# A change to a kernel

A Trainium2 kernel in raw Bass. Each change is traced through the code before it is run; then its result is given, and at the end why.

## The inputs

From the reference program:

~~~python
D_MODEL = 1024
BATCH = 1
SEQ = 512
DEPTH = 2
EPS = 1e-6
CHUNK = 64
HEAD_DIM = 128
HG_HEADS = D_MODEL // 2 // HEAD_DIM
HG_DK = HEAD_DIM
HG_DV = HEAD_DIM
HG_W = HG_HEADS * HG_DK
RET_HEADS = D_MODEL // 2 // HEAD_DIM
RET_DK = HEAD_DIM
RET_DV = HEAD_DIM
RET_W = RET_HEADS * RET_DK
EVEN_SPLITS = (HG_W, HG_W, HG_HEADS * HG_DV, HG_HEADS * HG_DV,
               RET_W, RET_W, RET_HEADS * RET_DV, RET_HEADS * RET_DV)
EVEN_MIX_W = HG_HEADS * HG_DV + RET_HEADS * RET_DV
GLA_HEADS = 4
GLA_K_W = D_MODEL // 2
GLA_V_W = D_MODEL
GLA_DK = GLA_K_W // GLA_HEADS
GLA_DV = GLA_V_W // GLA_HEADS
GLA_RANK = 16
GLA_GATE_NORM = 16.0
ODD_SPLITS = (GLA_K_W, GLA_K_W, GLA_V_W, GLA_V_W, GLA_RANK)
N_EXPERTS = 16
N_GROUPS = 4
EXPERTS_PER_GROUP = N_EXPERTS // N_GROUPS
TOP_K = 2
D_EXPERT = D_MODEL // 2
ROPE_BASE = 10000.0
N_EVEN = (DEPTH + 1) // 2
N_ODD = DEPTH // 2
kernel_name = "hybrid_hgrn2_retnet_gla_grouped_moe_adaln"
_drawn_inputs = setup_inputs
def setup_inputs(seed: int = 0) -> dict:
    key = jax.random.key(seed)
    ks = jax.random.split(key, 24)
    nrm = jax.random.normal
    D = D_MODEL
    return {
        "x": nrm(ks[0], (BATCH, SEQ, D), jnp.float32),
        "c": nrm(ks[1], (BATCH, D), jnp.float32),
        "w_ada": nrm(ks[2], (DEPTH, D, 6 * D), jnp.float32) * (0.5 * D ** -0.5),
        "b_ada": nrm(ks[3], (DEPTH, 6 * D), jnp.float32) * 0.02,
        "norm_mix_w": 1.0 + 0.05 * nrm(ks[4], (DEPTH, D), jnp.float32),
        "norm_ffn_w": 1.0 + 0.05 * nrm(ks[5], (DEPTH, D), jnp.float32),
        "w_in_even": nrm(ks[6], (N_EVEN, D, sum(EVEN_SPLITS)), jnp.float32) * D ** -0.5,
        "hg_lb_logits": 0.1 * nrm(ks[7], (DEPTH + 1, HG_W), jnp.float32),
        "hg_norm_w": 1.0 + 0.05 * nrm(ks[8], (N_EVEN, HG_HEADS * HG_DV), jnp.float32),
        "ret_norm_w": 1.0 + 0.05 * nrm(ks[9], (N_EVEN, RET_HEADS * RET_DV), jnp.float32),
        "w_out_even": nrm(ks[10], (N_EVEN, EVEN_MIX_W, D), jnp.float32) * EVEN_MIX_W ** -0.5,
        "w_in_odd": nrm(ks[11], (N_ODD, D, sum(ODD_SPLITS)), jnp.float32) * D ** -0.5,
        "w_gla_a2": nrm(ks[12], (N_ODD, GLA_RANK, GLA_K_W), jnp.float32) * GLA_RANK ** -0.5,
        "b_gla_a2": 0.02 * nrm(ks[13], (N_ODD, GLA_K_W), jnp.float32),
        "gla_norm_w": 1.0 + 0.05 * nrm(ks[14], (N_ODD, GLA_V_W), jnp.float32),
        "w_out_odd": nrm(ks[15], (N_ODD, GLA_V_W, D), jnp.float32) * GLA_V_W ** -0.5,
        "w_router": nrm(ks[16], (D, N_EXPERTS), jnp.float32) * D ** -0.5,
        "b_router": 0.01 * nrm(ks[17], (N_EXPERTS,), jnp.float32),
        "w_gate": nrm(ks[18], (DEPTH, N_EXPERTS, D, D_EXPERT), jnp.float32) * D ** -0.5,
        "w_up": nrm(ks[19], (DEPTH, N_EXPERTS, D, D_EXPERT), jnp.float32) * D ** -0.5,
        "w_down": nrm(ks[20], (DEPTH, N_EXPERTS, D_EXPERT, D), jnp.float32) * D_EXPERT ** -0.5,
        "final_norm_w": 1.0 + 0.05 * nrm(ks[21], (D,), jnp.float32),
    }
def setup_inputs(seed=0):
    import zlib
    import numpy as np
    out = dict(_drawn_inputs(seed))
    spreads = {}
    factors = {'hg_lb_logits': 25.04, 'b_gla_a2': 8.0, 'gla_norm_w': 2.93}
    for name, (base, spread) in spreads.items():
        noise = np.random.default_rng([zlib.crc32(name.encode()), seed]).standard_normal(out[name].shape)
        drawn = base * np.exp(spread * noise) if base else spread * noise
        out[name] = __import__('jax').numpy.asarray(drawn.astype(out[name].dtype))
    for name, factor in factors.items():
        out[name] = (out[name] * factor).astype(out[name].dtype)
    return out
~~~

## The kernel

This version passes the check below. Parts that the changes do not touch are left out, as marked.

~~~python
from contextlib import ExitStack
import numpy as np
import concourse.bass as bass
from concourse import mybir
F32 = mybir.dt.float32
U32 = mybir.dt.uint32
U8 = mybir.dt.uint8
ALU = mybir.AluOpType
ACT = mybir.ActivationFunctionType
AX = mybir.AxisListType.X
P = 128
D = 1024
S = 512
DEPTH = 2
EPS = 1e-6
NT = S // P
KD = D // P
# ... lines 18 to 20 left out
E = 16
# ... lines 22 to 32 left out
CONST_WIDTHS = [("ident", 128), ("select", 24), ("eps", 1), ("ones", 128), ("tri", 128), ("scanmask", 512),
                ("cos", 512), ("sin", 512),
                ("gamrow", 4 * 128), ("decay", 4 * 128), ("kdecay", 4), ("tokid", 4), ("iota_e", 16),
# ... lines 36 to 41 left out
NFIRST = CONST_AT["eps"][1]
# ... lines 43 to 46 left out
def constants():
# ... lines 48 to 69 left out
    put("tokid", p[:, None] + P * np.arange(NT)[None, :])
# ... lines 71 to 74 left out
    put("eps", EPS)
    put("select", (np.arange(24) == 12)[None, :])
    s = p[:, None]
    tt = p[None, :]
# ... lines 79 to 82 left out
def core_slots(kinds):
# ... lines 84 to 86 left out
    for i, h in enumerate(heads):
        nxt = heads[i + 1] if i + 1 < len(heads) else None
        p = prep(heads[i + 2]) if i + 2 < len(heads) else []
        out.append([("C", *h)] + ([("A", *nxt)] if nxt else []))
        out.append(p[0:1] + ([("B", *nxt)] if nxt else []) + [("D", *h)] + ([("B2", *nxt)] if nxt else []) +
# ... lines 92 to 94 left out
    kind, what, h = step
# ... lines 96 to 102 left out
def schedule():
    phases = []
    for kinds, names, ada in ((("ret", "hg"), ("rq", "rk", "rv", "hi", "hf", "hq", "rg", "hg", "wo0", "wo1"), True),
                              (("gla",), ("gq", "gk", "gv0", "gv1", "gg0", "gg1", "wo0", "wo1"), False)):
        st = []
        nxt = [0]
        if ada:
# ... lines 110 to 121 stand in the diff
            for step in core.pop(0):
                st.append(step)
                done.add(step)
        for name in names:
            if name == "wo0":
                assert not core
                st.append(("gb", 0 if ada else 2))
            for g in range(4):
# ... lines 130 to 132 left out
                st.append(("proj", name, g))
                done.add((name, g))
                if name == "gq":
                    st += [[("low", 0)], [("lowz", 0), ("lowz", 1)], [("lowz", 2), ("lowz", 3)], []][g]
                if name == "wo0" and g == 0:
                    st.append(("gb", 1 if ada else 3))
                if core and all(n in done for step in core[0] for n in needs(step)):
                    pop()
                if ada and g == 2 and name == "wo1":
                    st += [("adacol", 2 * NADA - 2), ("adacol", 2 * NADA - 1), ("adaT", 2)]
                if ada and (g % 2 == 1 if name not in ("rq", "wo1") else g < 2):
                    a = nxt[0]
                    nxt[0] += 1
                    if a - 2 >= 4:
                        st.append(("adacol", a - 2))
                        if a - 2 == sum(ADA_GROUPS[:2]) - 1:
                            st.append(("adaT", 1))
                    if a < 2 * NADA:
                        st.append(("ada", a))
# ... lines 152 to 158 stand in the diff
                if name == names[-3] and g == 2:
                    while core:
                        pop()
# ... lines 162 to 168 stand in the diff
    seen = {}
    out = []
    for st in phases:
        ph = []
        for step in st:
            kind = step[0]
            ph.append((step, seen.get(kind, 0)))
            seen[kind] = seen.get(kind, 0) + 1
        out.append(ph)
# ... lines 178 to 189 left out
def ring_units(phases):
    out = []
    for layer, st in enumerate(phases):
        units = []
        for step in st:
            u = ("ada", step[1]) if step[0] == "ada" else ("w", step[1]) if step[0] == "proj" else None
            if u and u not in units:
                units.append(u)
        out.append(units)
# ... lines 199 to 202 left out
    def add(self, ins):
        ins.then_inc(self.sem, 1)
        self.n += 1
    def wait(self):
        self.eng.wait_ge(self.sem, self.n)
    def link(self, ins):
        self.add(ins)
        self.wait()
# ... lines 211 to 213 left out
def trunk(nc, x, c, w_ada, b_ada, norm_mix_w, norm_ffn_w, w_in_even, hg_lb_logits, hg_norm_w, ret_norm_w,
# ... lines 215 to 219 left out
    with ExitStack() as ctx:
# ... lines 221 to 224 left out
        def dram(name, shape, dt=F32):
            return nc.dram_tensor(name, shape, dt, kind="Internal").ap()
        ring = sb("ring", [P, 6, UNIT])
        X = sb("X", [P, NT, D])
        HT = sb("HT", [P, KD, S])
        OT = sb("OT", [P, KD, S])
# ... lines 231 to 237 left out
        AM = sb("AM", [P, 4, KD])
        WR = sb("WR", [P, KD, E])
        BR = sb("BR", [P, E])
        cact = sb("cact", [P, KD])
        lb = sb("lb", [P, 3, 4])
        lbs = sb("lbs", [P, 4, 4])
        stat = sb("stat", [P, 4, NT])
        smal = sb("smal", [P, 2, 4, NCH])
        PS = ctx.enter_context(nc.psum_tensor("PS", [P, 8, 512], F32))
        def K(name):
            a, b = CONST_AT[name]
            return C[:, a:b]
# ... lines 250 to 296 left out
        HOT = [mx(16).rearrange("p (i n) -> p i n", i=NT), mx(17).rearrange("p (i n) -> p i n", i=NT)]
        COUNT = mx(15)[:, 0:P]
# ... lines 299 to 305 left out
        RT = MX[:, 20 * 512:24 * 512].rearrange("p (n i e) -> p n i e", n=32, i=NT)
# ... lines 307 to 315 left out
        cur = sb("cur", [P, 2], U32)
# ... lines 317 to 323 left out
        rows_in = sem("rows_in")
# ... lines 325 to 350 left out
        hot_ready = sem("hot_ready")
        first_ids = sem("first_ids")
        first_rows = sem("first_rows")
# ... lines 354 to 356 left out
        hT_dve = sem("hT_dve")
# ... lines 358 to 397 left out
        for l in range(DEPTH):
# ... lines 399 to 401 left out
            m.append({n: sem(f"{n}{l}") for n in names})
# ... lines 403 to 414 left out
        def unit_source(layer, key):
# ... lines 416 to 420 left out
                col = int(name[2])
            else:
# ... lines 423 to 430 stand in the diff
                if key[0] == "ada" and step == ("ada", key[1]):
                    last = (ada_acc, n + 1) if n >= ADA_GROUPS[0] else (ada_col, n + 1)
# ... lines 433 to 437 left out
                  ("gateB", w_gate, D, 1, 3), ("upB", w_up, D, 1, 4), ("downB", w_down, DE, 1, 5)]
        @block.sync
# ... lines 440 to 452 stand in the diff
                            sp.wait_ge(x_tile, 2 * NT)
                            sp.dma_start(WT, w_in_odd[0, :, 6 * 512:6 * 512 + GLA_RANK].rearrange("(k p) n -> p k n", p=P)
                                         ).then_inc(tail_in, 16)
                            sp.dma_start(A2, w_gla_a2[0]).then_inc(tail_in, 16)
                    if n >= 4:
                        sp.wait_ge(*used_after(l, units[l][n - 4]))
                    elif l == 1:
# ... lines 460 to 463 left out
                        v = keep(sp, regs[8], v)
                        sp.wait_ge(s_, v)
                    s, _v = unit_slot(l, key)
                    sp.dma_start(slot[s], unit_source(l, key)).then_inc(unit_in[l][s], 16)
                for name, w, rows, b, s in EXPERT:
                    if s < 4:
                        n = [k for k in range(len(units[l])) if k % 4 == s][-1]
                        sp.wait_ge(*used_after(l, units[l][n]))
                    else:
                        sp.wait_ge(o_stored, LAST_CORE[l])
                        sp.wait_ge(ada_stored, len(ADA_GROUPS))
                    view = slot_down[s] if rows == DE else slot[s]
                    sp.dma_start(view, expert_rows(w, l, b, rows)).then_inc(m[l][name], 16)
                sp.wait_ge(ctrl_ready, l + 1)
                last_pair = sp.value_load(ctrl[0:1, 0:1], min_val=E // 2 - 1, max_val=(E + MAXOVER) // 2 - 1)
                odd = sp.value_load(ctrl[0:1, 1:2], min_val=0, max_val=1)
                odd_reg = sp.alloc_register(f"sp_odd{l}")
                sp.reg_mov(odd_reg, odd)
                if l == 1:
                    sp.wait_ge(gb_ready, 3)
                    sp.dma_start(FW, final_norm_w.rearrange("(o n) -> o n", o=1).to_broadcast([P, D])).then_inc(fw_in, 16)
                def weights(i0, b):
                    expert = sp.value_load(ctrl[0:1, bass.ds(i0 * 2 + (4 + b), 1)], min_val=0, max_val=E - 1)
                    vals = [keep(sp, regs[3 * b], i0 * 2 + (b + 1)), keep(sp, regs[3 * b + 1], i0 * 4 + (2 * b + 2))]
                    for (name, w, rows, _, s), (done, v) in zip(
# ... lines 489 to 491 left out
                        sp.wait_ge(done, v)
                        view = slot_down[s] if rows == DE else slot[s]
                        sp.dma_start(view, src).then_inc(m[l][name], 16)
                with sp.Fori(0, last_pair) as i0:
                    for b in range(2):
                        weights(i0, b)
                with sp.If_ne(odd_reg, 0):
                    weights(last_pair, 0)
        @block.gpsimd
        def _(pool):
# ... lines 502 to 509 left out
            for l in range(DEPTH):
                ml = m[l]
                pool.wait_ge(consts_in, 32)
                for b in range(2):
                    pool.dma_start(start_dram[l, b], K("tokid")[:, 0:1]
                                   ).then_inc(ml["y_storedA" if b == 0 else "y_storedB"], 16)
                def gather(b):
                    pool.indirect_dma_start(G[b], None, xn_dram[l],
# ... lines 518 to 526 stand in the diff
                for i in range(NT):
                    for k in range(2):
                        pool.indirect_dma_start(list_dram[l], bass.IndirectOffsetOnAxis(ap=places[:, k, i:i + 1], axis=0),
# ... lines 530 to 537 left out
                def one_list(i, b):
# ... lines 539 to 545 left out
                    nc.gpsimd.tensor_copy(cur[:, b:b + 1], lists[:, bass.ds(r_col, 1)]).then_inc(ml["cur_set"], 1)
                    pool.wait_ge(lists_in, 16 * (l + 1))
                    pool.wait_ge(ml["cur_set"], r_cur)
                    gather(b)
# ... lines 550 to 573 left out
        def _(act):
# ... lines 575 to 578 left out
            act.dma_start(rows1[0:96, :], rv(b_ada, P)).then_inc(rows_in, 16)
            act.dma_start(rows1[96:112, :], rv(norm_mix_w, P)).then_inc(rows_in, 16)
            act.dma_start(rows1[112:128, :], rv(norm_ffn_w, P)).then_inc(rows_in, 16)
            at_ = 0
            for t in (c, hg_lb_logits, hg_norm_w, ret_norm_w, b_gla_a2, gla_norm_w):
                r = t.shape[0] * t.shape[1] // P
                act.dma_start(rows2[at_:at_ + r, :], rv(t, P)).then_inc(rows_in, 16)
# ... lines 586 to 589 left out
            a(lb[:, :, :], lb[:, :, :], ACT.Exp).then_inc(lbexp_ready, 1)
            def row_norm(n, i):
# ... lines 592 to 595 left out
                me.link(a(JUNK, X[:, i, :], ACT.Square, accum_out=stat[:, 0, i:i + 1]))
                a(stat[:, 1, i:i + 1], stat[:, 0, i:i + 1], ACT.Sqrt, bias=K("eps"), scale=1.0 / D).then_inc(root_ready, 1)
            def to_hT(n, i):
                shift = (n // 2) * 48 + (n % 2) * 24
                if n % 2:
                    act.wait_ge(xn_ready, NT * n + i + 1)
# ... lines 602 to 609 stand in the diff
                act.wait_ge(gb_psum, n + 1)
                GB = GBM if n % 2 == 0 else GBE
                for half in range(2):
# ... lines 613 to 616 left out
            for l in range(DEPTH):
                for (kind, *arg), n in phases[l]:
                    if kind == "st":
                        row_norm(*arg)
                        if tuple(arg) == (0, NT - 1):
# ... lines 622 to 624 left out
                            act.dma_start(BR[:, :], b_router.rearrange("(o n) -> o n", o=1).to_broadcast([P, E])).then_inc(cols_in, 16)
                    elif kind == "ht":
# ... lines 627 to 636 left out
                    elif kind == "lowz":
                        act.wait_ge(low_biased, arg[0] + 1)
                        me.link(a(EB[0], EB[0], ACT.Abs))
                        me.link(a(EB[0], EB[0], ACT.Exp, scale=-1.0))
                        a(EB[0], EB[0], ACT.Ln, bias=1.0).then_inc(low_ln, 1)
                    elif kind == "proj":
                        name, g = arg
                        bank = PS[:, n % 2, :]
                        if name in ("rq", "rk"):
# ... lines 646 to 650 left out
                            me.add(a(dst[:, g, :], bank, ACT.Copy))
                            me.add(a(SW[64:128, :], bank[0:64, :], ACT.Copy))
                            a(SW[0:64, :], bank[64:128, :], ACT.Copy).then_inc(taken[n % 2], 1)
                        elif name in ("hf", "hq"):
                            act.wait_ge(proj_done, n + 1)
                            a((FH if name == "hf" else QH)[:, g, :], bank, ACT.Sigmoid).then_inc(taken[n % 2], 1)
                        elif name in GATES:
                            act.wait_ge(proj_done, n + 1)
                            a(bank, bank, ACT.Silu).then_inc(gate_silu, 1)
                        elif name in ("gq", "gk"):
                            act.wait_ge(proj_done, n + 1)
                            a((QG if name == "gq" else KG)[:, g, :], bank, ACT.Copy).then_inc(taken[n % 2], 1)
# ... lines 663 to 666 left out
                    elif kind == "prep1" and arg[0] != "ret":
# ... lines 668 to 672 left out
                        me.add(a(EB[b], F[:, h, :], ACT.Exp))
                        for r in (1, 2, 3):
                            me.add(a(smal[:, b, r, :], smal[:, b, 0 if r == 1 else r, :], ACT.Exp))
                        me.wait()
                        a(F[:, h, :], F[:, h, :], ACT.Exp, scale=-1.0).then_inc(exp_ready, 1)
                    elif kind == "A":
# ... lines 679 to 681 left out
                        if what == "ret":
                            a(KTS, ps, ACT.Copy, scale=K("kdecay")[:, h:h + 1]).then_inc(keys_copied, 1)
# ... lines 684 to 693 left out
                    elif kind == "D":
# ... lines 695 to 697 left out
                        me.link(a(RR, PS[:, 2, :], ACT.Ln, bias=K("eps"), scale=1.0 / dv))
                        a(RR, RR, ACT.Exp, scale=-0.5).then_inc(o_rstd, 1)
                    elif kind == "gb":
# ... lines 701 to 706 stand in the diff
                a(RT[:, 0, :, :], RT[:, 0, :, :], ACT.Exp).then_inc(logits_exp, 1)
                regs = [act.alloc_register(f"act{l}_r{k}") for k in range(4)]
                act.wait_ge(ctrl_ready, l + 1)
# ... lines 710 to 714 left out
                def rows_out(b, v):
                    act.wait_ge(ml["rowsT_done"], v)
                    for k in range(4):
                        ins = a(GT[b][:, k, :], PS[:, 0, k * P:(k + 1) * P], ACT.Identity,
# ... lines 719 to 731 left out
                          ACT.Copy).then_inc(ml["prodT_copied"], 1)
                with act.Fori(0, pairs) as i:
                    for b in range(2):
# ... lines 735 to 740 stand in the diff
                        to_hT(n_ + 1, i - 2)
                if l == 0:
                    to_hT(n_ + 1, NT - 2)
# ... lines 744 to 752 left out
        def _(dve):
            me = Chain(dve, dve_step)
            v = nc.vector
            tt, ts, stt = v.tensor_tensor, v.tensor_scalar, v.scalar_tensor_tensor
# ... lines 757 to 762 left out
            tt(lb[:, :, :], L, lbs[:, 1:2, :].to_broadcast([P, 3, 4]), ALU.subtract).then_inc(lbmax_ready, 1)
# ... lines 764 to 768 left out
            me.link(ts(lbs[:, 1, :], lbs[:, 0, :], -1.0, 1.0, ALU.mult, ALU.add))
            me.link(v.memset(CZ, 0.0))
            dve.wait_ge(c_ready, 1)
            v.tensor_copy(CZ[:, :, 3:4], cact[:, :].unsqueeze(2)).then_inc(cz_ready, 1)
            n_core = 0
            def modulation_scale(n):
                base = (n // 2) * 48 + (n % 2) * 24
                w = VC[:, 96 + 16 * (n % 2) + KD * (n // 2):][:, 0:KD]
                stt(AM[:, n, :], MOD[:, base + KD:base + 2 * KD], 1.0, w, ALU.add, ALU.mult).then_inc(am_ready, 1)
            def to_hT(n, i):
# ... lines 779 to 786 stand in the diff
                dve.wait_ge(root_ready, NT * n + i + 1)
                me.link(v.reciprocal(stat[:, 3, i:i + 1], stat[:, 1, i:i + 1]))
                ts(XN[n % 2][:, i, :], X[:, i, :], stat[:, 3, i:i + 1], None, ALU.mult).then_inc(xn_ready, 1)
            def final_norm(i):
                dve.wait_ge(root_ready, NT * 4 + i + 1)
                me.link(v.reciprocal(stat[:, 3, i:i + 1], stat[:, 1, i:i + 1]))
                stt(XN[0][:, i, :], X[:, i, :], stat[:, 3, i:i + 1], FW, ALU.mult, ALU.mult).then_inc(fin_ready, 1)
            def gate_diagonals(n):
                gate = (n // 2) * 48 + (n % 2) * 24 + 16
                DG = DGM if n % 2 == 0 else DGE
                for j in range(KD):
                    ins = ts(DG[:, j * P:(j + 1) * P], ident, MOD[:, gate + j:gate + j + 1], None, ALU.mult)
                    if j < KD - 1:
                        me.add(ins)
                ins.then_inc(diag_ready, 1)
            def decays(F, h, b):
                me.link(v.tensor_tensor_scan(BB, K("scanmask"), F[:, h, :], 0.0, ALU.mult, ALU.add))
                B3 = BB.rearrange("p (c n) -> p c n", c=NCH)
                mid = B3[:, :, CHUNK // 2 - 1:CHUNK // 2]
                me.add(v.tensor_copy(smal[:, b, 0, :].unsqueeze(2), mid))
                me.link(v.tensor_copy(smal[:, b, 3, :].unsqueeze(2), B3[:, :, CHUNK - 1:CHUNK]))
                me.add(tt(smal[:, b, 2, :], smal[:, b, 3, :], smal[:, b, 0, :], ALU.subtract))
                tt(F[:, h, :].rearrange("p (c n) -> p c n", c=NCH), B3, mid.to_broadcast([P, NCH, CHUNK]),
                   ALU.subtract).then_inc(mid_ready, 1)
            def decayed(F, K_, Q, b, qscale):
                c3 = lambda t: t.rearrange("p (c n) -> p c n", c=NCH)
                me.add(stt(Q, Q, qscale, EB[b], ALU.mult, ALU.mult))
                me.link(tt(K_, K_, F, ALU.mult))
                me.add(tt(c3(EB[b]), c3(Q), smal[:, b, 1, :].unsqueeze(2).to_broadcast([P, NCH, CHUNK]), ALU.mult))
                tt(c3(F), c3(K_), smal[:, b, 2, :].unsqueeze(2).to_broadcast([P, NCH, CHUNK]),
# ... lines 817 to 819 left out
            for l in range(DEPTH):
# ... lines 821 to 826 left out
                for (kind, *arg), n in phases[l]:
                    if kind == "ht":
# ... lines 829 to 832 left out
                    elif kind == "st":
# ... lines 834 to 839 left out
                    elif kind == "ada":
# ... lines 841 to 845 left out
                        k0 = KD // 2 if a_ < ADA_GROUPS[0] else 0
                        for k in range(k0, KD):
                            if k == k0:
                                ins = ts(ACC[a_ % 2], slot[s][:, k, :], cact[:, k:k + 1], None, ALU.mult)
                            else:
                                ins = stt(ACC[a_ % 2], slot[s][:, k, :], cact[:, k:k + 1], ACC[a_ % 2], ALU.mult, ALU.add)
                            if k < KD - 1:
# ... lines 853 to 863 left out
                    elif kind == "lowz":
# ... lines 865 to 869 left out
                        ts(EB[0], z, bias, None, ALU.add).then_inc(low_biased, 1)
# ... lines 871 to 873 left out
                    elif kind == "proj":
                        name, g = arg
                        bank = PS[:, n % 2, :]
# ... lines 877 to 882 left out
                        elif name in ("rv", "hi", "gv0", "gv1"):
# ... lines 884 to 886 left out
                            v.tensor_copy(dst[name], bank).then_inc(taken[n % 2], 1)
# ... lines 888 to 895 left out
                        elif name in ("wo0", "wo1"):
# ... lines 897 to 903 left out
                            tt(JT, bank, GBM[:, u * 512:u * 512 + 512], ALU.mult).then_inc(taken[n % 2], 1)
# ... lines 905 to 911 left out
                    elif kind == "prepF":
# ... lines 913 to 917 left out
                        elif what == "hg":
# ... lines 919 to 922 left out
                            ts(KB[n % 2], F, -1.0, 1.0, ALU.mult, ALU.add).then_inc(f_ready, 1)
# ... lines 924 to 958 left out
                    elif kind in ("B", "B2"):
# ... lines 960 to 970 left out
                        for j, c_ in enumerate(cs):
# ... lines 972 to 975 left out
                            else:
                                dec = float(gamma[h]) if what == "ret" else smal[:, b, 3, c_:c_ + 1]
                                ins = stt(ST[:, c_ + 1, :], ST[:, c_, :], dec, u_, ALU.mult, ALU.add)
# ... lines 979 to 996 left out
                bc = lambda s_: s_.unsqueeze(2).to_broadcast([P, NT, E])
                LG, PR, SEL, TMP, OH1, OH2, SLE, MM, RK = (t(k) for k in range(9))
# ... lines 999 to 1009 left out
                me.link(tt(SEL, PR, BR[:, :].unsqueeze(1).to_broadcast([P, NT, E]), ALU.add))
# ... lines 1011 to 1017 left out
                bg = lambda s_: s_.unsqueeze(2).to_broadcast([P, NT, GROUPS])
                me.link(tt(gi(GEQ), gi(GSC), bg(sm_(2)), ALU.is_ge))
                me.link(stt(gi(GEQ), gi(GEQ), -BIG, K("iota_g_big").unsqueeze(1).to_broadcast([P, NT, GROUPS]),
                            ALU.mult, ALU.add))
                me.link(red(sm_(3), gi(GEQ), ALU.min))
                me.link(tt(gi(GSC), gi(GEQ), bg(sm_(3)), ALU.is_equal))
                me.link(ts(GPN, GSC, -1.0, 1e30, ALU.add, ALU.mult))
                b16 = lambda ap: ap.unsqueeze(2).to_broadcast([P, NT * GROUPS, EPG])
                me.link(tt(g16(SEL), g16(SEL), b16(GSC), ALU.mult))
                me.link(tt(g16(SEL), g16(SEL), b16(GPN), ALU.add))
                def pick(OH, s_):
                    me.link(red(sm_(s_), SEL, ALU.max))
                    me.link(tt(TMP, SEL, bc(sm_(s_)), ALU.is_ge))
                    me.link(stt(TMP, TMP, -BIG, K("iota_e_big").unsqueeze(1).to_broadcast([P, NT, E]), ALU.mult, ALU.add))
                    me.link(red(sm_(s_), TMP, ALU.min))
                    me.link(tt(OH, TMP, bc(sm_(s_)), ALU.is_equal))
                pick(OH1, 4)
                me.link(stt(SEL, OH1, -3e38, SEL, ALU.mult, ALU.add))
                pick(OH2, 5)
                tt(MM, OH1, OH2, ALU.add).then_inc(picks_ready, 1)
                for OH, o_ in ((OH1, 6), (OH2, 7)):
                    me.link(tt(TMP, PR, OH, ALU.mult))
                    me.link(red(sm_(o_), TMP, ALU.add))
                me.link(tt(sm_(8), sm_(6), sm_(7), ALU.add))
                me.link(v.reciprocal(sm_(9), sm_(8)))
                me.add(tt(sm_(6), sm_(6), sm_(9), ALU.mult))
# ... lines 1044 to 1062 stand in the diff
                me.link(tt(cmp8, rowt[:, 2:3, :].to_broadcast([P, MAXOVER, E]),
                           K("iota_j").unsqueeze(2).to_broadcast([P, MAXOVER, E]), ALU.is_le))
                over = ctrlf[:, 2 + E:2 + E + MAXOVER]
                me.link(red(over, cmp8, ALU.add))
                me.link(ts(over, over, float(E - 1), None, ALU.min))
                total = rowt[:, 2, E - 1:E]
                for k in range(2, MAXOVER, 2):
                    me.link(stt(ctrlf[:, 0:1], total, float(k), ctrlf[:, 0:1], ALU.is_ge, ALU.add))
# ... lines 1071 to 1078 stand in the diff
                me.link(ts(TMP, RK, float(P), None, ALU.is_ge))
                me.link(tt(TMP, TMP, rowt[:, 3:4, :].to_broadcast([P, NT, E]), ALU.mult))
                me.link(tt(SLE, TMP, RK, ALU.add))
                me.link(stt(SLE, K("iota_e").unsqueeze(1).to_broadcast([P, NT, E]), float(P), SLE, ALU.mult, ALU.add))
                for OH, k in ((OH1, 0), (OH2, 1)):
                    me.link(tt(TMP, SLE, OH, ALU.mult))
                    me.link(red(sm_(10 + k), TMP, ALU.add))
                both = small[:, 10:12, :]
                nlist = small[:, 2:4, :]
                me.link(ts(nlist, both, 0.5 - P / 2, 1.0 / P, ALU.add, ALU.mult))
                me.link(ts(nlist, nlist, ROUND, None, ALU.add))
                me.link(ts(nlist, nlist, -ROUND, None, ALU.add))
                me.link(ts(nlist, nlist, float(1 - P * NLIST), None, ALU.mult))
                me.add(v.tensor_copy(slots[:, :, :], both))
                stt(places[:, :, :], both, float(NLIST), nlist, ALU.mult, ALU.add).then_inc(slots_ready, 1)
# ... lines 1094 to 1100 left out
                def rows_out(b, val):
                    dve.wait_ge(ml["rowsT_done"], val)
                    for k in range(4, KD):
                        ins = ts(GT[b][:, k, :], PS[:, 1, (k - 4) * P:(k - 3) * P], AM[:, n_, k:k + 1],
# ... lines 1105 to 1133 left out
                for i in range(NT):
                    for k in range(2):
                        dve.wait_ge(yg_in[2 * i + k], 16 * (l + 1))
                        ins = stt(X[:, i, :], YG[i][k], sm_(6 + k)[:, i:i + 1], X[:, i, :], ALU.mult, ALU.add)
# ... lines 1138 to 1155 left out
        def _(pe):
            mm = nc.tensor.matmul
            pe.wait_ge(firsts_in, 16)
            pe.wait_ge(rows_in, 16 * 9)
# ... lines 1160 to 1162 left out
            def to_hT(n, i):
# ... lines 1164 to 1167 left out
                elif n % 2:
                    if i == 0:
                        pe.wait_ge(gb_ready, n + 1)
                    else:
# ... lines 1172 to 1178 stand in the diff
                pe.wait_ge(hT_act, NT * n + i + 1)
                pe.wait_ge(hT_dve, NT * n + i + 1)
            def gate_rows(n):
# ... lines 1182 to 1186 left out
                for half in range(2):
                    ins = mm(PS[:, 4 + half, :], ones, DG[:, half * 512:half * 512 + 512], start=True, stop=True)
                ins.then_inc(gb_psum, 1)
# ... lines 1190 to 1197 stand in the diff
                        n_, i = arg
                        hT_complete(n_, i)
                        pe.wait_ge(cols_in, 32)
                        for k in range(KD):
                            ins = mm(PS[0:E, 6, i * P:(i + 1) * P], WR[:, k, :], HT[:, k, i * P:(i + 1) * P],
                                     start=k == 0, stop=k == KD - 1)
                        if i == NT - 1:
                            ins.then_inc(logitsT_done, 1)
                    elif kind == "adacol":
# ... lines 1207 to 1211 left out
                        if g_ == 0:
# ... lines 1213 to 1215 left out
                            for k in range(KD // 2):
                                mm(PS[0:count, 7, :], CZ[:, k, 3 - r:3 - r + count], slot[s][:, k, :],
                                   start=r == 0 and k == 0, stop=False, skip_group_check=True)
                        pe.wait_ge(ada_acc, a_ + 1)
                        mm(PS[0:count, 7, :], K("select")[:, 12 - r:12 - r + count], ACC[a_ % 2],
# ... lines 1221 to 1229 left out
                    elif kind == "low":
                        pe.wait_ge(tail_in, 32)
                        for k in range(KD):
                            ins = mm(PS[0:GLA_RANK, 7, :], WT[:, k, :], HT[:, k, :], start=k == 0, stop=k == KD - 1)
                        ins.then_inc(low_done, 1)
                    elif kind == "lowz":
# ... lines 1236 to 1239 left out
                        mm(PS[:, 4 + h % 2, :], A2[:, h * P:(h + 1) * P], GA, start=True, stop=True).then_inc(low_z, 1)
                    elif kind == "proj":
                        name, g = arg
                        bank = PS[:, n % 2, :]
# ... lines 1244 to 1252 left out
                        for k in range(KD):
                            if name[0:2] == "wo":
                                lhs, rhs = OT[:, k, g * P:(g + 1) * P], slot[s][:, k, :]
                            elif name in ("rv", "hi", "gv0", "gv1"):
                                lhs, rhs = HT[:, k, g * P:(g + 1) * P], slot[s][:, k, :]
                            else:
                                lhs, rhs = slot[s][:, k, g * P:(g + 1) * P], HT[:, k, :]
                            ins = mm(bank, lhs, rhs, start=k == 0, stop=k == KD - 1)
# ... lines 1261 to 1281 left out
                    elif kind in ("B", "B2"):
# ... lines 1283 to 1295 left out
                        for c_ in FILLS[what][f]:
# ... lines 1297 to 1301 left out
                            ins = mm(PS[:, bank_, col:col + width], keys[:, i, :],
                                     V[:, i, h * width:(h + 1) * width], start=True, stop=True)
                        ins.then_inc(u_done, 1)
                    elif kind == "C":
# ... lines 1306 to 1317 left out
                        for d in range(width // P):
                            o_ = PS[:, 6 + d, :]
                            for i in range(NT):
                                sl = slice(i * P, (i + 1) * P)
                                mm(o_[:, sl], V[:, i, h * width + d * P:h * width + (d + 1) * P], mask[:, sl],
                                   start=i == 0, stop=False, skip_group_check=True)
                            for c_ in range(1, S // step_):
                                sl = slice(c_ * step_, (c_ + 1) * step_)
                                ins = mm(o_[:, sl], ST[:, c_, d * P:(d + 1) * P], EB[n % 2][:, sl], start=False,
                                         stop=c_ == S // step_ - 1, skip_group_check=True)
                        ins.then_inc(o_done, 1)
                    elif kind == "D":
# ... lines 1330 to 1335 left out
                        for d in range(nh):
                            ins = mm(PS[:, 2, :], ones, SQ[:, d, :], start=d == 0, stop=d == nh - 1)
# ... lines 1338 to 1347 left out
                MM = RT[:, 7, :, :]
                mm(PS[:, 3, 0:NT * E].rearrange("p (i e) -> p i e", i=NT), K("tri"), MM, start=True, stop=False,
                   skip_group_check=True)
                for j in range(NT):
                    rest = NT - j
                    ins = mm(PS[:, 3, (j + 1) * E:(NT + 1) * E].rearrange("p (i e) -> p i e", i=rest), ones,
# ... lines 1354 to 1364 stand in the diff
                odd_reg = pe.alloc_register(f"pe_odd{l}")
                pe.reg_mov(odd_reg, odd)
                regs = [pe.alloc_register(f"pe{l}_r{k}") for k in range(4)]
                def rows_in_T(b):
                    for k in range(KD):
                        ins = nc.tensor.transpose(PS[:, k // 4, (k % 4) * P:(k % 4 + 1) * P],
                                                  G[b][:, k * P:(k + 1) * P], ident)
                        if k % 4 == 3:
                            ins.then_inc(ml["rowsT_done"], 1)
# ... lines 1374 to 1380 stand in the diff
                    i2 = keep(pe, regs[1], i * 2)
                    i4 = keep(pe, regs[2], i * 4)
                    gate, up, down = slot[3 * b], slot[3 * b + 1], slot_down[3 * b + 2]
# ... lines 1384 to 1387 left out
                    for k in range(KD):
                        ins = mm(PS[:, 2, :], GT[b][:, k, :], gate[:, k, :], start=k == 0, stop=k == KD - 1)
# ... lines 1390 to 1400 left out
                    for k in range(KD):
                        ins = mm(PS[:, 3, 0:256], GT[b][:, k, :], up[:, k, 0:256], start=k == 0, stop=k == KD - 1)
                    ins.then_inc(ml["up_done"], 1)
                    for k in range(KD):
# ... lines 1405 to 1407 left out
                        ins = mm(PS[:, 4, 0:256], GT[b][:, k, :], up[:, k, 256:512], start=k == 0, stop=k == KD - 1)
# ... lines 1409 to 1411 left out
                    for f in range(KE):
# ... lines 1413 to 1417 left out
                        for h_ in range(2):
                            ins = mm(PS[:, 6 + h_, :], AT[:, f, :], down[:, f, h_ * 512:h_ * 512 + 512],
# ... lines 1420 to 1433 left out
def kernel(**inputs):
# ... lines 1435 to 1439 left out
    for name, a in [(n, inputs[n]) for n in _INS] + [("consts", table), ("cmask", mask)]:
        a = np.ascontiguousarray(a)
        arrays[f"in_{name}"] = a
        args.append(nc.dram_tensor(f"in_{name}", a.shape, mybir.dt.from_np(a.dtype), kind="ExternalInput").ap())
    args.append(nc.dram_tensor("out_0", (1, S, D), F32, kind="ExternalOutput").ap())
# ... lines 1445 to 1447 left out
~~~

## The check

Each version is built for the chip and then run in the instruction-level simulator with its race detector on. The run must end, and the outputs must be finite and agree with the reference within bounds. A version can fail by a data race, a semaphore race, a deadlock, NaN or inf, wrong values, a read of memory that it has not written, or a refusal by the build. The simulator fills memory that was never written with NaN and refuses most reads of bytes that still belong to an earlier tile.

## Change 1, to the kernel above

~~~diff
--- before.py
+++ after.py
@@ -110,12 +110,17 @@
             for a in range(4):
                 st.append(("ada", a))
                 st.append(("adacol", a))
-                if a == 1:
-                    st += [("st", 0, i) for i in range(NT)]
+                if a >= 1:
+                    st += [("st", 0, i) for i in ([], [0, 1], [2, 3], [])[a]]
+                if a == 2:
+                    st += [("tr", 0, 0), ("tr", 0, 1)]
             st.append(("adaT", 0))
             nxt[0] = 4
             st.append(("am", 0))
-            st += [("ht", 0, i) for i in range(NT)]
+            for i in range(NT):
+                if i >= 2:
+                    st.append(("tr", 0, i))
+                st.append(("ht", 0, i))
         core = core_slots(kinds)
         done = set()
         def pop():
@@ -152,7 +157,7 @@
                 if name == "wo1":
                     n = 3 - 2 * ada
                     if g >= 1:
-                        st.append(("ht", n, g - 1))
+                        st += [("tr", n, g - 1), ("ht", n, g - 1)]
                     if g >= 2:
                         st.append(("logits", n, g - 2))
                     st.append(("st", n, g))
@@ -162,7 +167,7 @@
                     st.append(("diag", 0 if ada else 2))
                     st += [("diag", 1 if ada else 3), ("am", 1 if ada else 3)]
         n = 3 - 2 * ada
-        st += [("logits", n, NT - 2), ("ht", n, NT - 1), ("logits", n, NT - 1)]
+        st += [("logits", n, NT - 2), ("tr", n, NT - 1), ("ht", n, NT - 1), ("logits", n, NT - 1)]
         phases.append(st)
     return phases
 def number(phases):
@@ -423,8 +428,14 @@
                 w = (w_in_even if layer == 0 else w_in_odd)[0]
                 col = W_COLS[name]
             return w[:, col * 512:col * 512 + 512].rearrange("(k p) n -> p k n", p=P)
-        def hT_bank(i):
-            return 4 if i % 2 == 0 else 2
+        ACT_TILES = [4, 4, 6, 4]
+        def hT_at(n, i, k):
+            bank = 4 if i % 2 == 0 else 2
+            if k >= ACT_TILES[n]:
+                bank += 1
+            elif k >= 4:
+                bank = 6 + i % 2
+            return PS[:, bank, k % 4 * P:(k % 4 + 1) * P]
         def used_after(layer, key):
             last = None
             for step, n in phases[layer]:
@@ -440,13 +451,14 @@
         def _(sp):
             regs = [sp.alloc_register(f"sp_r{k}") for k in range(9)]
             last_pair = odd = None
-            sp.wait_ge(rows_in, 16 * 9)
             for l in range(DEPTH):
                 order = list(range(len(units[l]))) if l == 0 else [3, 0, 1, 2] + list(range(4, len(units[l])))
                 for n in order:
                     key = units[l][n]
                     if n == 2 and l == 1:
                         sp.wait_ge(x_tile, 2 * NT)
+                    if n == 1 and l == 0:
+                        sp.wait_ge(rows_in, 16 * 9)
                     if n == 2 and l == 0:
                         sp.dma_start(X[:, :, :], x[0].rearrange("(t p) d -> p t d", p=P)).then_inc(x_in, 16)
                     if n == 4 and l == 1:
@@ -518,9 +530,9 @@
                                             bass.IndirectOffsetOnAxis(ap=cur[:, b:b + 1], axis=0)
                                             ).then_inc(ml["rows_gatheredA" if b == 0 else "rows_gatheredB"], 16)
                 pool.wait_ge(xn_stored, 16 * NT * (l + 1))
-                pool.wait_ge(first_rows, l + 1)
-                gather(0)
-                gather(1)
+                for b in range(2):
+                    pool.wait_ge(first_rows, 2 * l + b + 1)
+                    gather(b)
                 pool.wait_ge(lists_zeroed, 16 * (DEPTH + MAXOVER))
                 pool.wait_ge(slots_ready, l + 1)
                 tok = K("tokid")
@@ -602,8 +614,8 @@
                     act.dma_start(xn_dram[n // 2][i * P:(i + 1) * P, :], XN[1][:, i, :]).then_inc(xn_stored, 16)
                 act.wait_ge(am_ready, n + 1)
                 act.wait_ge(hT_psum, NT * n + i + 1)
-                for k in range(4):
-                    ins = a(HT[:, k, i * P:(i + 1) * P], PS[:, hT_bank(i), k * P:(k + 1) * P], ACT.Identity,
+                for k in range(ACT_TILES[n]):
+                    ins = a(HT[:, k, i * P:(i + 1) * P], hT_at(n, i, k), ACT.Identity,
                             bias=MOD[:, shift + k:shift + k + 1], scale=AM[:, n, k:k + 1])
                 ins.then_inc(hT_act, 1)
             def gate_rows(n):
@@ -701,6 +713,7 @@
                         gate_rows(arg[0])
                 n_ = 2 * l + 1
                 ml = m[l]
+                a(stat[:, 2, 0:1], K("eps"), ACT.Exp)
                 act.wait_ge(logitsT_done, l + 1)
                 a(LT, PS[0:E, 6, :], ACT.Copy).then_inc(logitsT_copied, 1)
                 act.wait_ge(logits_shifted, l + 1)
@@ -735,6 +748,7 @@
                         one_list(i, b)
                 with act.If_ne(odd_reg, 0):
                     one_list(pairs, 0)
+                a(stat[:, 2, 1:2], K("eps"), ACT.Sqrt)
                 for i in range(NT):
                     row_norm(n_ + 1, i)
                     if l == 0 and i >= 2:
@@ -779,8 +793,8 @@
                 shift = (n // 2) * 48 + (n % 2) * 24
                 dve.wait_ge(am_ready, n + 1)
                 dve.wait_ge(hT_psum, NT * n + i + 1)
-                for k in range(4, KD):
-                    ins = ts(HT[:, k, i * P:(i + 1) * P], PS[:, hT_bank(i) + 1, (k - 4) * P:(k - 3) * P],
+                for k in range(ACT_TILES[n], KD):
+                    ins = ts(HT[:, k, i * P:(i + 1) * P], hT_at(n, i, k),
                              AM[:, n, k:k + 1], MOD[:, shift + k:shift + k + 1], ALU.mult, ALU.add)
                 ins.then_inc(hT_dve, 1)
             def row_norm(n, i):
@@ -1044,19 +1058,18 @@
                 me.add(tt(sm_(7), sm_(7), sm_(9), ALU.mult))
                 me.link(v.tensor_tensor_scan(COUNT, ones, ones, 0.0, ALU.mult, ALU.add))
                 dve.wait_ge(ranks_done, l + 1)
+                me.link(stt(TMP, PS[:, 3, 0:NT * E].rearrange("p (i e) -> p i e", i=NT), 1.0, MM, ALU.add, ALU.mult))
+                for e in range(2):
+                    tt(HOT[e], TMP[:, :, e:e + 1].to_broadcast([P, NT, P]),
+                       COUNT.unsqueeze(1).to_broadcast([P, NT, P]), ALU.is_equal).then_inc(hot_ready, 1)
                 me.add(v.tensor_copy(rowt[:, 0, :], PS[:, 3, NT * E:NT * E + E]))
                 me.link(v.tensor_copy(RK, PS[:, 3, 0:NT * E].rearrange("p (i e) -> p i e", i=NT)))
-                me.link(stt(TMP, RK, 1.0, MM, ALU.add, ALU.mult))
-                for e in range(2):
-                    ins = tt(HOT[e], TMP[:, :, e:e + 1].to_broadcast([P, NT, P]),
-                             COUNT.unsqueeze(1).to_broadcast([P, NT, P]), ALU.is_equal)
-                    if e == 0:
-                        me.add(ins)
-                ins.then_inc(hot_ready, 1)
                 me.link(ts(rowt[:, 1, :], rowt[:, 0, :], float(P), None, ALU.is_gt))
                 me.link(stt(rowt[:, 1, :], rowt[:, 0, :], float(2 * P), rowt[:, 1, :], ALU.is_gt, ALU.add))
                 me.link(stt(rowt[:, 1, :], rowt[:, 0, :], float(3 * P), rowt[:, 1, :], ALU.is_gt, ALU.add))
                 me.link(v.tensor_tensor_scan(rowt[:, 2, :], ones[:, 0:E], rowt[:, 1, :], 0.0, ALU.mult, ALU.add))
+                dve.wait_ge(first_ids, 2 * l + 1)
+                v.tensor_copy(cur[:, 0:1], PS[:, 2, 0:1]).then_inc(first_rows, 1)
                 me.link(v.memset(ctrlf[:, :], 0.0))
                 me.link(v.tensor_copy(ctrlf[:, 2:2 + E], K("iota_e")))
                 cmp8 = RT[:, 10:12, :, :].rearrange("p a i e -> p (a i) e")
@@ -1071,8 +1084,8 @@
                 me.link(stt(ctrlf[:, 1:2], ctrlf[:, 0:1], -2.0, total, ALU.mult, ALU.add))
                 me.link(ts(ctrlf[:, 0:1], ctrlf[:, 0:1], float(E // 2 - 1), None, ALU.add))
                 v.tensor_copy(ctrl[:, :], ctrlf[:, :]).then_inc(ctrl_ready, 1)
-                dve.wait_ge(first_ids, l + 1)
-                v.tensor_copy(cur[:, :], PS[:, 2, 0:2]).then_inc(first_rows, 1)
+                dve.wait_ge(first_ids, 2 * l + 2)
+                v.tensor_copy(cur[:, 1:2], PS[:, 6, 0:1]).then_inc(first_rows, 1)
                 me.link(tt(rowt[:, 3, :], rowt[:, 2, :], rowt[:, 1, :], ALU.subtract))
                 me.link(tt(rowt[:, 3, :], rowt[:, 3, :], K("iota_e"), ALU.subtract))
                 me.link(ts(rowt[:, 3, :], rowt[:, 3, :], float(E - 1), float(P), ALU.add, ALU.mult))
@@ -1172,7 +1185,7 @@
                         pe.wait_ge(o_rstd, LAST_CORE[n // 2])
                         pe.wait_ge(keys_copied, LAST_CORE[n // 2])
                 for k in range(KD):
-                    ins = nc.tensor.transpose(PS[:, hT_bank(i) + k // 4, (k % 4) * P:(k % 4 + 1) * P],
+                    ins = nc.tensor.transpose(hT_at(n, i, k),
                                               XN[n % 2][:, i, k * P:(k + 1) * P], ident)
                 ins.then_inc(hT_psum, 1)
             def hT_complete(n, i):
@@ -1190,8 +1203,9 @@
             sums, scores = 0, 0
             for l in range(DEPTH):
                 for (kind, *arg), n in phases[l]:
-                    if kind == "ht":
+                    if kind == "tr":
                         to_hT(*arg)
+                    elif kind == "ht":
                         if tuple(arg) == (0, NT - 1):
                             hT_complete(*arg)
                     elif kind == "logits":
@@ -1354,11 +1368,12 @@
                              RT[:, 7, j:j + 1, :].to_broadcast([P, rest, E]), start=False, stop=j == NT - 1,
                              skip_group_check=True)
                 ins.then_inc(ranks_done, 1)
-                pe.wait_ge(hot_ready, l + 1)
                 for e in range(2):
+                    pe.wait_ge(hot_ready, 2 * l + e + 1)
                     for i in range(NT):
-                        ins = mm(PS[:, 2, e:e + 1], HOT[e][:, i, :], K("tokid")[:, i:i + 1], start=i == 0, stop=i == NT - 1)
-                ins.then_inc(first_ids, 1)
+                        ins = mm(PS[:, 2 + 4 * e, 0:1], HOT[e][:, i, :], K("tokid")[:, i:i + 1],
+                                 start=i == 0, stop=i == NT - 1)
+                    ins.then_inc(first_ids, 1)
                 pe.wait_ge(ctrl_ready, l + 1)
                 pairs = pe.value_load(ctrl[0:1, 0:1], min_val=E // 2 - 1, max_val=(E + MAXOVER) // 2 - 1) + 1
                 odd = pe.value_load(ctrl[0:1, 1:2], min_val=0, max_val=1)
@@ -1374,7 +1389,7 @@
                 pe.wait_ge(ml["rows_gatheredA"], 16)
                 rows_in_T(0)
                 pe.wait_ge(slots_ready, l + 1)
-                pe.wait_ge(first_rows, l + 1)
+                pe.wait_ge(first_rows, 2 * l + 2)
                 pe.wait_ge(gb_ready, n_ + 1)
                 def one_list(i, b):
                     i1 = keep(pe, regs[0], i * 16 + 16)
~~~

### Trace

1. The hunks, in order.
- `schedule`, first layer: `st` steps become two after ada 1 and two after ada 2. A new kind `tr` (the PE transpose) appears twice after ada 2, then once before each `ht` with i of 2 or more.
- `wo1` and the tail: each `ht` gains a `tr` directly before it.
- `hT_at` and `ACT_TILES = [4, 4, 6, 4]` replace `hT_bank`; for n=2, tiles 4 and 5 go to bank 6 or 7.
- SP: the `rows_in` wait moves to just before unit 1 of layer 0.
- Pool: two gathers, each with its own `first_rows` count.
- ACT: the tile count comes from the table; dummy Exp and Sqrt into `stat[:, 2, 0:1]` and `stat[:, 2, 1:2]`.
- DVE: tile range; HOT computed from PSUM bank 3; `hot_ready` and `first_rows` now count two per layer; `cur` is written in two columns.
- PE: `hT_at`; `tr` and `ht` separated; ids for list 0 in bank 2 and list 1 in bank 6; `first_ids` counts two per layer.

2. Can the new first-layer order deadlock? The steps are ada0, adacol0, ada1, adacol1, st0, st1, ada2, adacol2, st2, st3, tr0, tr1, ada3, adacol3, adaT, am, ht0, ht1, tr2, ht2, tr3, ht3. The index expression gives [0, 1] at a=1, [2, 3] at a=2 and [] at a=3. SP issues the X load before unit 2, after unit 1, and neither waits on a compute step. PE at tr0 needs `xn_ready` 1, which DVE raises in st0, earlier in its list. ACT reaches ht0 after its st steps and waits for `am_ready`; DVE's am follows adaT on PE, which follows tr1. Tiles 2 and 3 reuse banks 4,5 and 2,3 only after ht0 and ht1 stand in the ACT and DVE lists. No cycle is visible. The waits at the head of PE's `to_hT` (lines 1164 to 1167) are left out.

3. Do tr0 and tr1, now earlier, meet other PSUM users? For n=0 the limit is 4, so k 0..3 is bank 4 and k 4..7 bank 5 at i=0, and banks 2 and 3 at i=1. The open adacol group is `PS[0:count, 7, :]`, bank 7. A `first_mm` clear is confined to one bank, as the Trainium skill's PSUM page states, so bank 7's partial sum survives. The start-up copy from PSUM on DVE precedes `xn_ready` on that queue. The bank of adaT is in omitted lines and is not guessed.

4. Does every engine accept `tr`? PE handles it first, calling `to_hT`; `ht` keeps `hT_complete` only for (0, 3). The printed ACT and DVE chains test kinds by name and have no branch for `tr`. `number` counts each kind separately, so other counts do not shift. For n=1 and 3, `tr` sits directly before `ht`, so PE's work stays in the former order.

5. Do the n=2 tile addresses agree? At i=0: k 0..3 bank 4, k=4 gives `bank = 6` columns 0..127, k=5 columns 128..255, and k=6,7 satisfy `k >= 6`, so bank 5 columns 256..511. At i=1: banks 2, 7 and 3. At i=3: again 2, 7 and 3. ACT reads k 0..5, thus banks 4 and 6 or 2 and 7; DVE reads k 6,7, thus 5 or 3. ACT and DVE share no bank within a tile, and HT is written once per k.

6. Who used banks 6 and 7 before n=2? The expert down products, `PS[:, 6 + h_, :]`. The n=2 transposes read XN[0], produced from X after `yg_in`; those rows come from stored expert outputs, evacuated earlier from the banks. The chain through `xn_ready` covers both banks. The next user of bank 7 is `low`, placed after proj ("gq", 0), whose operand is the whole `HT[:, k, :]`; it can be right only once `hT_act` and `hT_dve` are complete for n=2. That wait is in left-out lines.

7. The HOT rewrite. `stt(TMP, PS[:, 3, ...], 1.0, MM, ALU.add, ALU.mult)` yields (rank+1)*MM, the same as before through RK. One PSUM tensor input is legal on VectorE. It is linked, so both HOT reads of TMP are safe. PE waits for 2l+1 before reading HOT[0] and 2l+2 before HOT[1]: in layer 0, 1 and 2; in layer 1, 3 and 4. Both increments come from one FIFO engine, so the lower count means HOT[0].

8. Is TMP overwritten while HOT[1] still reads it? The next writer is `ts(TMP, RK, ...)`, after `dve.wait_ge(first_ids, 2 * l + 2)`, and PE raises that only after `hot_ready` 2l+2. This closes without a link. The dropped `me.add` also lowers `me.n`, so Chain stays consistent.

9. The ids. PE writes bank 2 column 0 with start at i=0, then raises `first_ids`; DVE reads `PS[:, 2, 0:1]` while PE writes bank 6, a different bank. Bank 6 last held the transposed logits, copied by ACT into LT; the routing that made MM depends on that copy, so PE's overwrite follows it through `picks_ready`. DVE reads bank 6 after 2l+2. PE does not write bank 2 or 6 again before `first_rows` 2l+2; `rows_in_T(0)` uses banks 0 and 1.

10. Waits between DVE and PE: DVE's wait on 2l+1 precedes `ctrl_ready`, while PE needs only HOT[0] for that count. PE then waits for `ctrl_ready`, which comes before DVE's wait on 2l+2, and PE raised 2l+2 already. There is no cycle.

11. Pool: `gather(0)` waits for 2l+1 and reads `cur[:, 0:1]`; DVE's later write is `cur[:, 1:2]`, disjoint. The first `cur` writer in a list loop comes after 2l+2. One doubt remains: gather(0) may now run while PE reads HOT[1], so a G[0] placed over mx(17) would race. G's placement is left out, so nothing printed supports that overlap.

12. The dummy activations. `stat` is [P, 4, NT]; the printed uses are rows 0, 1 and 3, so row 2 has no printed reader. K("eps") holds 1e-6; Exp gives about 1 and Sqrt 1e-3, both finite. The layer-1 rewrites come after the `me.link` in `row_norm`, where ACT waits for an ACT instruction later than both layer-0 writes.

13. SP: only unit 0 now starts before the `rows_in` wait. It fills a ring slot and signals `unit_in`. Nothing printed puts rows1 or rows2 in the ring, and `rows_in` arrival alone would not have protected a read of them.

14. Weighing: no certain fault appears. The riskiest new access is PE's list-1 ids in bank 6 beside DVE's read of bank 2; it closes by the bank split and `dve.wait_ge(first_ids, 2 * l + 2)`. Residual risk lies in hidden aliases of G and in adaT's bank, where a race would be the first failure. The forecast is a pass.

Verdict before the run: it passes the check (chance of passing: 84 in 100).

### Result

The version passed the check.

## Why change 1 passed

A near version failed with a data race:

~~~text
PsumBankConflict: PSUM bank conflict (core 0): Activation READ(PS) and the earlier DVE READ(PS) both use PSUM bank 5, partitions 0-31, and nothing orders them: the earlier instruction is DVE instruction #649 and engine Activation is only synchronized with DVE instructions through #645.
[cut]
~~~

From that version to this one:

~~~diff
--- before.py
+++ after.py
@@ -430,6 +430,11 @@
             return w[:, col * 512:col * 512 + 512].rearrange("(k p) n -> p k n", p=P)
         ACT_TILES = [4, 4, 6, 4]
-        def hT_bank(i):
-            return 4 if i % 2 == 0 else 2
+        def hT_at(n, i, k):
+            bank = 4 if i % 2 == 0 else 2
+            if k >= ACT_TILES[n]:
+                bank += 1
+            elif k >= 4:
+                bank = 6 + i % 2
+            return PS[:, bank, k % 4 * P:(k % 4 + 1) * P]
         def used_after(layer, key):
             last = None
@@ -611,5 +616,5 @@
                 act.wait_ge(hT_psum, NT * n + i + 1)
                 for k in range(ACT_TILES[n]):
-                    ins = a(HT[:, k, i * P:(i + 1) * P], PS[:, hT_bank(i) + k // 4, k % 4 * P:(k % 4 + 1) * P], ACT.Identity,
+                    ins = a(HT[:, k, i * P:(i + 1) * P], hT_at(n, i, k), ACT.Identity,
                             bias=MOD[:, shift + k:shift + k + 1], scale=AM[:, n, k:k + 1])
                 ins.then_inc(hT_act, 1)
@@ -790,5 +795,5 @@
                 dve.wait_ge(hT_psum, NT * n + i + 1)
                 for k in range(ACT_TILES[n], KD):
-                    ins = ts(HT[:, k, i * P:(i + 1) * P], PS[:, hT_bank(i) + 1, (k - 4) * P:(k - 3) * P],
+                    ins = ts(HT[:, k, i * P:(i + 1) * P], hT_at(n, i, k),
                              AM[:, n, k:k + 1], MOD[:, shift + k:shift + k + 1], ALU.mult, ALU.add)
                 ins.then_inc(hT_dve, 1)
@@ -1181,5 +1186,5 @@
                         pe.wait_ge(keys_copied, LAST_CORE[n // 2])
                 for k in range(KD):
-                    ins = nc.tensor.transpose(PS[:, hT_bank(i) + k // 4, (k % 4) * P:(k % 4 + 1) * P],
+                    ins = nc.tensor.transpose(hT_at(n, i, k),
                                               XN[n % 2][:, i, k * P:(k + 1) * P], ident)
                 ins.then_inc(hT_psum, 1)
~~~

The easiest break is the uneven split. `ACT_TILES = [4, 4, 6, 4]` gives ACT six of the eight transposed tiles for n=2, and DVE the last two.

The near version kept the old addressing, `hT_bank(i) + k // 4`. For even i, ACT then reads k=4 and 5 in bank 5 columns 0 to 255, while DVE reads k=6 and 7 from `hT_bank(i) + 1`, also bank 5, columns 256 to 511. The columns are disjoint, but both engines start on the same `hT_psum` count and nothing orders one against the other.

The message names exactly that: an Activation read and a DVE read, both in bank 5, unordered. That the step is n=2 is likely; the message does not print it, but only that entry exceeds 4.

The rule is in the message and in the Trainium skill's PSUM page: two engines on one bank and quadrant collide, reads against reads included.

In `hT_at`, `elif k >= 4: bank = 6 + i % 2` moves tiles 4 and 5 to bank 6 or 7, and `if k >= ACT_TILES[n]: bank += 1` keeps DVE on 5 or 3. ACT uses 4 and 6 or 2 and 7, so the sets are disjoint for any pair of tiles. The earlier kernel was protected by its even split at k=4, one whole bank per engine.

The trace in hindsight. The forecast was right. Step 5 decided it: it computed bank 6 for k=4 and 5, bank 5 for k=6 and 7 at i=0, and banks 2, 7 and 3 at odd i, and concluded that ACT and DVE share no bank. Recounting gives the same. 

Step 14 nevertheless named the list-1 ids as the riskiest access instead of the split of step 5.

Steps 2, 3, 6, 9, 11 and 13 leaned on left-out lines: the head of PE's `to_hT`, adaT's bank, the wait before `low`, the start of the rank code, the placement of G, and rows1 and rows2. The pass settles those doubts for the simulator only; a chip was not run.

To carry over. When a change moves the split of PSUM tiles between ScalarE and VectorE, recompute each engine's banks from the new split: disjoint columns of one bank still conflict, even when both engines only read.
